# Reordering the tail of the expert pipeline: weight order, hidden and output phases, and hidden-state buffers for experts 14 and 15

A Trainium2 kernel in raw Bass, reviewed for correctness before it was run.

## The reference

~~~python
import jax, jax.numpy as jnp
from jax import lax
import numpy as np
D_MODEL = 1024
BATCH = 1
SEQ = 256
DEPTH = 1
DEC_BATCH = 1
DEC_SEQ = 256
PAST_LEN = 128
GRID_W = 64
NA_HEADS = 8
NA_HEAD_DIM = 64
NA_WIDTH = NA_HEADS * NA_HEAD_DIM
NA_ROWS = 8
NA_COLS = 16
NA_KEY_COLS = 2 * NA_COLS
SG_WIDTH = 512
SG_GROUPS = 4
SG_GROUP_DIM = SG_WIDTH // SG_GROUPS
SG_CHUNK = 128
CV_WIDTH = 512
CV_KERNEL = 31
IN_WIDTH = 3 * NA_WIDTH + 2 * SG_WIDTH + 2 * CV_WIDTH
SPLIT_POINTS = (NA_WIDTH, 2 * NA_WIDTH, 3 * NA_WIDTH, 3 * NA_WIDTH + SG_WIDTH,
                3 * NA_WIDTH + 2 * SG_WIDTH, 3 * NA_WIDTH + 2 * SG_WIDTH + CV_WIDTH)
N_BRANCH = 3
N_EXPERTS = 16
N_GROUPS = 4
EXPERTS_PER_GROUP = N_EXPERTS // N_GROUPS
TOP_K = 2
EXPERT_FF = 512
ALPHA = (2 * DEPTH) ** 0.25
BETA = (8 * DEPTH) ** -0.25
LN_EPS = 1e-5
NEG_INF = -1e30
kernel_name = "hybrid_na_sgmlp_conv_moe_encoder"
def layer_norm(x, g, b):
    xf = x.astype(jnp.float32)
    mu = jnp.mean(xf, axis=-1, keepdims=True)
    var = jnp.mean(jnp.square(xf - mu), axis=-1, keepdims=True)
    y = (xf - mu) * lax.rsqrt(var + LN_EPS) * g.astype(jnp.float32) + b.astype(jnp.float32)
    return y.astype(x.dtype)
def neighbourhood_attention(q, k, v, rpb):
    B, L, H, Dh = q.shape
    rows = L // GRID_W
    wr = min(NA_ROWS, rows)
    n_cb = GRID_W // NA_COLS
    r = np.arange(rows)
    key_rows = np.clip(r - wr // 2, 0, rows - wr)[:, None] + np.arange(wr)
    q_cols = np.arange(GRID_W).reshape(n_cb, NA_COLS)
    key_cols = (np.clip(q_cols[:, 0] - NA_COLS // 2, 0, GRID_W - NA_KEY_COLS)[:, None]
                + np.arange(NA_KEY_COLS))
    col_start = np.clip(q_cols - NA_COLS // 2, 0, GRID_W - NA_COLS)
    kc = key_cols[:, None, :]
    col_valid = (kc >= col_start[:, :, None]) & (kc < col_start[:, :, None] + NA_COLS)
    row_off = key_rows - r[:, None] + NA_ROWS - 1
    col_off = np.clip(kc - q_cols[:, :, None] + NA_COLS - 1, 0, 2 * NA_COLS - 2)
    bias = rpb.astype(jnp.float32)[:, row_off[:, None, None, :, None], col_off[None, :, :, None, :]]
    qg = q.reshape(B, rows, n_cb, NA_COLS, H, Dh)
    kg = k.reshape(B, rows, GRID_W, H, Dh)[:, key_rows[:, None, :, None], key_cols[None, :, None, :]]
    vg = v.reshape(B, rows, GRID_W, H, Dh)[:, key_rows[:, None, :, None], key_cols[None, :, None, :]]
    s = jnp.einsum('brjqhd,brjwkhd->bhrjqwk', qg * (Dh ** -0.5), kg).astype(jnp.float32) + bias
    s = jnp.where(col_valid[:, :, None, :], s, NEG_INF)
    p = jax.nn.softmax(s, axis=(-2, -1)).astype(v.dtype)
    o = jnp.einsum('bhrjqwk,brjwkhd->brjqhd', p, vg)
    return o.reshape(B, L, H * Dh)
def token_mixer(x, w_in, b_in, w_gate, b_gate, rpb, w_a_o, sg_ln_g, sg_ln_b, w_s, b_s, w_b_o,
                conv_w, conv_b, cv_ln_g, cv_ln_b, w_c_o, w_o, b_o):
    B, L, D = x.shape
    z = x @ w_in + b_in
    q, k, v, u_sg, v_sg, glu_a, glu_g = jnp.split(z, SPLIT_POINTS, axis=-1)
    hd = (B, L, NA_HEADS, NA_HEAD_DIM)
    a = neighbourhood_attention(q.reshape(hd), k.reshape(hd), v.reshape(hd), rpb) @ w_a_o
    u = jax.nn.gelu(u_sg)
    vs = layer_norm(jax.nn.gelu(v_sg), sg_ln_g, sg_ln_b)
    vs = vs.reshape(B, L // SG_CHUNK, SG_CHUNK, SG_GROUPS, SG_GROUP_DIM)
    sv = jnp.einsum('gts,bnsgc->bntgc', w_s, vs) + b_s.T[:, :, None]
    bb = (u * sv.reshape(B, L, SG_WIDTH)) @ w_b_o
    h = glu_a * jax.nn.sigmoid(glu_g)
    h = lax.conv_general_dilated(h, conv_w[:, None, :], window_strides=(1,), padding='SAME',
                                 dimension_numbers=('NWC', 'WIO', 'NWC'),
                                 feature_group_count=CV_WIDTH) + conv_b
    c = jax.nn.silu(layer_norm(h, cv_ln_g, cv_ln_b)) @ w_c_o
    g = jax.nn.sigmoid((x @ w_gate + b_gate).astype(jnp.float32)).astype(x.dtype)
    g = g.reshape(B, L, N_BRANCH, D)
    merged = g[:, :, 0] * a + g[:, :, 1] * bb + g[:, :, 2] * c
    return merged @ w_o + b_o
def grouped_moe(x, w_router, b_router, w_e1, w_e3, w_e2):
    B, L, D = x.shape
    xt = x.reshape(B * L, D)
    s = jax.nn.sigmoid((xt @ w_router).astype(jnp.float32))
    sb = (s + b_router.astype(jnp.float32)).reshape(-1, N_GROUPS, EXPERTS_PER_GROUP)
    group_score = lax.top_k(sb, TOP_K)[0].sum(-1)
    gmask = jnp.argmax(group_score, axis=-1)[:, None] == jnp.arange(N_GROUPS)
    masked = jnp.where(gmask[:, :, None], sb, -jnp.inf).reshape(-1, N_EXPERTS)
    _, idx = lax.top_k(masked, TOP_K)
    w = jnp.take_along_axis(s, idx, axis=-1)
    w = w / jnp.sum(w, axis=-1, keepdims=True)
    gates = jnp.sum(jax.nn.one_hot(idx, N_EXPERTS, dtype=jnp.float32) * w[..., None], axis=1).astype(x.dtype)
    y = jnp.zeros_like(xt)
    for e in range(N_EXPERTS):
        h = jax.nn.silu(xt @ w_e1[e]) * (xt @ w_e3[e])
        y = y + gates[:, e:e + 1] * (h @ w_e2[e])
    return y.reshape(B, L, D)
def run_trunk(x, emb_ln_g, emb_ln_b, w_in, b_in, w_gate, b_gate, rpb, w_a_o, sg_ln_g, sg_ln_b,
              w_s, b_s, w_b_o, conv_w, conv_b, cv_ln_g, cv_ln_b, w_c_o, w_o, b_o, ln1_g, ln1_b,
              w_router, b_router, w_e1, w_e3, w_e2, ln2_g, ln2_b):
    x = layer_norm(x, emb_ln_g, emb_ln_b)
    for l in range(DEPTH):
        m = token_mixer(x, w_in[l], b_in[l], w_gate[l], b_gate[l], rpb[l], w_a_o[l], sg_ln_g[l], sg_ln_b[l],
                        w_s[l], b_s[l], w_b_o[l], conv_w[l], conv_b[l], cv_ln_g[l], cv_ln_b[l], w_c_o[l],
                        w_o[l], b_o[l])
        x = layer_norm(ALPHA * x + m, ln1_g[l], ln1_b[l])
        f = grouped_moe(x, w_router, b_router, w_e1[l], w_e3[l], w_e2[l])
        x = layer_norm(ALPHA * x + f, ln2_g[l], ln2_b[l])
    return x
def setup_inputs(seed: int = 0) -> dict:
    key = jax.random.key(seed)
    ks = iter(jax.random.split(key, 40))
    def nrm(shape, scale):
        return jax.random.normal(next(ks), shape, jnp.float32) * scale
    D = D_MODEL
    x_prompt = nrm((BATCH, SEQ, D), 1.0)
    x_sample = nrm((DEC_BATCH, DEC_SEQ, D), 1.0)
    emb_ln_g = 1.0 + nrm((D,), 0.02)
    emb_ln_b = nrm((D,), 0.02)
    col_scale = jnp.concatenate([jnp.ones((2 * NA_WIDTH,), jnp.float32),
                                 jnp.full((NA_WIDTH,), BETA, jnp.float32),
                                 jnp.ones((2 * SG_WIDTH + 2 * CV_WIDTH,), jnp.float32)])
    w_in = nrm((DEPTH, D, IN_WIDTH), D ** -0.5) * col_scale
    b_in = nrm((DEPTH, IN_WIDTH), 0.02)
    w_gate = nrm((DEPTH, D, N_BRANCH * D), D ** -0.5)
    b_gate = nrm((DEPTH, N_BRANCH * D), 0.02)
    rpb = nrm((DEPTH, NA_HEADS, 2 * NA_ROWS - 1, 2 * NA_COLS - 1), 0.1)
    w_a_o = nrm((DEPTH, NA_WIDTH, D), NA_WIDTH ** -0.5)
    sg_ln_g = 1.0 + nrm((DEPTH, SG_WIDTH), 0.02)
    sg_ln_b = nrm((DEPTH, SG_WIDTH), 0.02)
    w_s = nrm((DEPTH, SG_GROUPS, SG_CHUNK, SG_CHUNK), 0.5 * SG_CHUNK ** -0.5)
    b_s = 1.0 + nrm((DEPTH, SG_GROUPS, SG_CHUNK), 0.01)
    w_b_o = nrm((DEPTH, SG_WIDTH, D), SG_WIDTH ** -0.5)
    conv_w = nrm((DEPTH, CV_KERNEL, CV_WIDTH), CV_KERNEL ** -0.5)
    conv_b = nrm((DEPTH, CV_WIDTH), 0.02)
    cv_ln_g = 1.0 + nrm((DEPTH, CV_WIDTH), 0.02)
    cv_ln_b = nrm((DEPTH, CV_WIDTH), 0.02)
    w_c_o = nrm((DEPTH, CV_WIDTH, D), CV_WIDTH ** -0.5)
    w_o = nrm((DEPTH, D, D), BETA * D ** -0.5)
    b_o = nrm((DEPTH, D), 0.02)
    ln1_g = 1.0 + nrm((DEPTH, D), 0.02)
    ln1_b = nrm((DEPTH, D), 0.02)
    w_router = nrm((D, N_EXPERTS), D ** -0.5)
    b_router = nrm((N_EXPERTS,), 0.01)
    w_e1 = nrm((DEPTH, N_EXPERTS, D, EXPERT_FF), D ** -0.5)
    w_e3 = nrm((DEPTH, N_EXPERTS, D, EXPERT_FF), D ** -0.5)
    w_e2 = nrm((DEPTH, N_EXPERTS, EXPERT_FF, D), BETA * EXPERT_FF ** -0.5)
    ln2_g = 1.0 + nrm((DEPTH, D), 0.02)
    ln2_b = nrm((DEPTH, D), 0.02)
    return {"x_prompt": x_prompt, "x_sample": x_sample, "emb_ln_g": emb_ln_g, "emb_ln_b": emb_ln_b,
            "w_in": w_in, "b_in": b_in, "w_gate": w_gate, "b_gate": b_gate, "rpb": rpb, "w_a_o": w_a_o,
            "sg_ln_g": sg_ln_g, "sg_ln_b": sg_ln_b, "w_s": w_s, "b_s": b_s, "w_b_o": w_b_o,
            "conv_w": conv_w, "conv_b": conv_b, "cv_ln_g": cv_ln_g, "cv_ln_b": cv_ln_b, "w_c_o": w_c_o,
            "w_o": w_o, "b_o": b_o, "ln1_g": ln1_g, "ln1_b": ln1_b, "w_router": w_router,
            "b_router": b_router, "w_e1": w_e1, "w_e3": w_e3, "w_e2": w_e2, "ln2_g": ln2_g, "ln2_b": ln2_b}
def reference(x_prompt, x_sample, emb_ln_g, emb_ln_b, w_in, b_in, w_gate, b_gate, rpb, w_a_o,
              sg_ln_g, sg_ln_b, w_s, b_s, w_b_o, conv_w, conv_b, cv_ln_g, cv_ln_b, w_c_o, w_o, b_o,
              ln1_g, ln1_b, w_router, b_router, w_e1, w_e3, w_e2, ln2_g, ln2_b):
    weights = (emb_ln_g, emb_ln_b, w_in, b_in, w_gate, b_gate, rpb, w_a_o, sg_ln_g, sg_ln_b,
               w_s, b_s, w_b_o, conv_w, conv_b, cv_ln_g, cv_ln_b, w_c_o, w_o, b_o, ln1_g, ln1_b,
               w_router, b_router, w_e1, w_e3, w_e2, ln2_g, ln2_b)
    y_prompt = run_trunk(x_prompt, *weights)
    y_sample = run_trunk(x_sample, *weights)
    return (y_prompt, y_sample)
_drawn_inputs = setup_inputs
def setup_inputs(seed=0):
    import zlib
    import numpy as np
    out = dict(_drawn_inputs(seed))
    spreads = {}
    factors = {'b_gate': 4.28,
     'rpb': 3.386,
     'sg_ln_g': 8.0,
     'sg_ln_b': 6.225,
     'b_s': 4.319,
     'cv_ln_g': 3.726,
     'cv_ln_b': 3.226,
     'ln2_g': 2.932,
     'ln2_b': 2.769}
    for name, (base, spread) in spreads.items():
        noise = np.random.default_rng([zlib.crc32(name.encode()), seed]).standard_normal(out[name].shape)
        drawn = base * np.exp(spread * noise) if base else spread * noise
        out[name] = __import__('jax').numpy.asarray(drawn.astype(out[name].dtype))
    for name, factor in factors.items():
        out[name] = (out[name] * factor).astype(out[name].dtype)
    return out
~~~

## The kernel before

This version passed the check below.

Parts that the change does not touch are left out, as marked.

~~~python
from contextlib import ExitStack
import concourse.bass as bass
from concourse import mybir
P = 128
F32 = mybir.dt.float32
F32R = mybir.dt.float32r
I32 = mybir.dt.int32
ALU = mybir.AluOpType
ACT = mybir.ActivationFunctionType
AX = mybir.AxisListType
D = 1024
DC = D // P
T = 512
TT = T // P
SEQ = 256
W = 512
WC = W // P
GRID = 64
ROWS = SEQ // GRID
QCOLS = 16
KCOLS = 32
WINDOW = (0, 8, 24, 32)
PATTERN = (0, 1, 1, 2)
SHIFT = (0, -8, -16)
TAPS = 31
HALO = TAPS // 2
EXPERTS = 16
SLOTS = 128
FF = 512
ALPHA = 2.0 ** 0.25
EPS = 1e-5
QSCALE = 64 ** -0.5
RAW = 6
MORE = 6
RING = RAW + 3 * MORE
SPLIT = 3
M_SPLIT = 4
M_AHEAD = M_SPLIT - 1
UNIT = 1024
C_IDENT, C_BEFORE, C_IOTA, C_ONES = 0, 128, 256, 384
C_TOKEN = 512
C_HIGHER = 516
C_MASK = 532
C_ALL = C_MASK + 3 * KCOLS
V_IN, V_GATE, V_CONVB, V_CVG, V_CVB, V_EMBG, V_EMBB = 0, 28, 52, 56, 60, 64, 72
V_LN1G, V_LN1B, V_ALL = 80, 88, 96
U_GLU, U_V, U_VSG, U_QK, U_USG = 0, 8, 12, 16, 24
U_MERGE = 28
U_LAST = U_MERGE + 24
U_WO = U_LAST + 12
R_CONV = 2
U_MOE = U_WO + 8
U_OVER = U_MOE + 12 * EXPERTS
class Banks:
# ... lines 55 to 58 left out
    def loop(self, times, units, uses):
        used, full = list(self.used), list(self.full)
        for name, bank, unit in uses:
            self.at[name] = [bank, used[bank], full[bank], unit, units]
            used[bank] += 1
            full[bank] += unit is None
        for name, bank, _ in uses:
            self.at[name] += [used[bank] - self.used[bank], full[bank] - self.full[bank]]
        self.used = [a + (b - a) * times for a, b in zip(self.used, used)]
        self.full = [a + (b - a) * times for a, b in zip(self.full, full)]
def plan_banks():
# ... lines 70 to 107 left out
    for n in range(2):
        for t in range(TT):
            b.use(("mixed", n, t), 4 * n + t, U_WO + 4 * n + 3 if n == 0 or t == TT - 1 else None)
    b.use("router_bias", 3)
    for t in range(TT):
# ... lines 113 to 116 left out
    return b
M_H1, M_H3, M_Y, M_XT, M_HT, M_INFO = 0, 1, 2, 4, 6, 7
def encoder_layer(nc, A, out_prompt, out_sample):
    banks = plan_banks()
    ctx = ExitStack()
    m_used, m_full = list(banks.used), list(banks.full)
    def sem(name):
        return ctx.enter_context(nc.semaphore(name))
    x0_dram = nc.dram_tensor("x0_scratch", (T, D), F32).ap()
    v_dram = nc.dram_tensor("v_scratch", (T, W), F32).ap()
    rpb_dram = nc.dram_tensor("rpb_scratch", (QCOLS, A["rpb"].shape[1] * A["rpb"].shape[2] * A["rpb"].shape[3]),
                              F32).ap()
    x1_dram = nc.dram_tensor("x1_scratch", (T, D), F32).ap()
    y_dram = nc.dram_tensor("y_scratch", (2 * T, D), F32).ap()
    def sb(stack, name, shape, dt=F32):
        return stack.enter_context(nc.sbuf_tensor(name, [P] + shape, dt))
# ... lines 133 to 247 left out
    slot_none = sb(moe, "slot_none", [1])
    slot_info = sb(moe, "slot_info", [2, 2])
    slot_kept = sb(moe, "slot_kept", [2, 2])
    w_hi_more = sb(moe, "w_hi_more", [M_SPLIT - SPLIT, UNIT], F32R)
    w_lo_more = sb(moe, "w_lo_more", [M_SPLIT - SPLIT, UNIT], F32R)
    xg = sb(moe, "xg", [2, D])
    xgT_hi = sb(moe, "xgT_hi", [2, DC, SLOTS], F32R)
    xgT_lo = sb(moe, "xgT_lo", [2, DC, SLOTS], F32R)
    h_silu = sb(moe, "h_silu", [FF])
    h = sb(moe, "h", [FF])
    hT_hi = sb(moe, "hT_hi", [4, SLOTS], F32R)
    hT_lo = sb(moe, "hT_lo", [4, SLOTS], F32R)
    y = sb(moe, "y", [2, D])
    raw_late = sb(moe, "raw_late", [MORE, UNIT])
    psum = [ctx.enter_context(nc.psum_tensor(f"bank{b}", [P, 512], F32)) for b in range(8)]
# ... lines 263 to 317 left out
    scaled = sem("scaled")
    x1_ready = [sem(f"x1_ready{t}") for t in range(TT)]
    x1_stored = sem("x1_stored")
    router_scaled = sem("router_scaled")
    selected = sem("selected")
    routed = sem("routed")
    flag_ready = sem("flag_ready")
    onehot_ready = sem("onehot_ready")
    token_ready = sem("token_ready")
    rows_ready = sem("rows_ready")
    gathered = [sem(f"gathered{q}") for q in range(2)]
    xg_hi = sem("xg_hi")
    hT_hi_done = sem("hT_hi_done")
    y_stored = [sem(f"y_stored{q}") for q in range(2)]
    all_stored = sem("all_stored")
    lower_stored = sem("lower_stored")
    first_loaded = [sem(f"first_loaded{t}") for t in range(TT)]
    second_loaded = [sem(f"second_loaded{t}") for t in range(TT)]
    y_summed = sem("y_summed")
    final_step = sem("final_step")
    last_centred = sem("last_centred")
    out_ready = sem("out_ready")
    out_stored = sem("out_stored")
    def nth(j, per=0, i=None):
        return j if i is None or not per else i * per + j
    def bank(name):
        return psum[banks.at[name][0]]
    def filled(name, i=None):
        b, _, full, unit, units, _, more = banks.at[name]
        if unit is None:
            return psum_full[b], nth(full + 1, more, i)
        return unit_used, nth(unit + 1, units, i)
    def empty(name, i=None):
        b, used, _, _, _, more, _ = banks.at[name]
        return psum_free[b], nth(used, more, i)
    def drained(name, i=None):
        b, used, _, _, _, more, _ = banks.at[name]
        return psum_free[b], nth(used + 1, more, i)
    def frees(name):
        return psum_free[banks.at[name][0]]
    def fills(name):
        return psum_full[banks.at[name][0]]
    def ring_slot(j):
        return (j - U_MOE) % RING if j < U_OVER else (j - U_OVER) % (RING // 2)
    def raw_slot(j):
        if j < U_MOE:
            return raw[:, j % RAW, :]
        s = ring_slot(j)
        return (raw_more, raw, raw_late, raw_rows)[s // MORE][:, s % MORE, :]
    def raw_there(j, per=0, i=None):
# ... lines 368 to 370 left out
        before = U_MOE // RAW if s // MORE == 1 else 0
        if j < U_OVER:
            turn, ring = (j - U_MOE) // RING, RING
        else:
            turn, ring = (U_OVER - U_MOE) // RING + (j - U_OVER) // (RING // 2), RING // 2
        at = s % MORE if s // MORE == 1 else RAW + (s if s < MORE else s - RAW)
        return raw_loaded[at], nth(16 * (before + turn + 1), 16 * per // ring, i)
# ... lines 378 to 419 left out
    def _(sp):
        def load(j, source, n, per=0, i=None):
            if RAW <= j < U_MOE:
                sp.wait_ge(lo_cast, nth(j - RAW + 1, per, i))
            if U_MOE + MORE <= j < U_MOE + 2 * MORE or j >= U_OVER:
                sp.wait_ge(lo_cast, nth(j - RAW - MORE + 1, per, i))
            elif j >= U_MOE + RING:
# ... lines 427 to 437 left out
        for t in range(TT):
            x = (A["x_prompt"], A["x_sample"])[t // 2][0]
            sp.dma_start(x_in[:, t, :], x[tokens_of(t % 2), :]).then_inc(x_loaded[t], 16)
        copy, heads, table_row = rpb_dram.shape[1], A["rpb"].shape[2] * A["rpb"].shape[3], A["rpb"].shape[3]
        def load_bias(h2, hp, qr):
            for pat, j in ((0, 0), (1, 1), (2, 3)):
                at = (2 * hp + h2) * heads + (7 - qr) * table_row + 15 + SHIFT[pat]
                source = bass.AP(tensor=rpb_dram.tensor, offset=rpb_dram.offset + at,
                                 ap=[[copy - 1, QCOLS], [table_row, ROWS], [1, KCOLS]])
                rows = slice(64 * h2 + QCOLS * qr, 64 * h2 + QCOLS * (qr + 1))
                sp.dma_start(bias[rows, hp, j, :].rearrange("p (r c) -> p r c", r=ROWS), source).then_inc(
# ... lines 449 to 486 left out
        for n in range(2):
            for k in range(4):
                load(U_WO + 4 * n + k, w_o[:, 2 * k:2 * k + 2, n * 512:(n + 1) * 512], 512)
        def load_expert(kind, j, e, per=0, i=None):
            for k in range(4):
                if kind == 2:
                    source = w_e2[:, e, 2 * (k % 2):2 * (k % 2) + 2, (k // 2) * 512:(k // 2 + 1) * 512]
                else:
                    source = (w_e1 if kind == 1 else w_e3)[:, e, 2 * k:2 * k + 2, :]
                if i is not None:
                    source = source.rearrange("p e c n -> p (e c) n")
                load(j + k, source, 512, per, i)
        load_expert(1, U_MOE, 0)
        load_expert(3, U_MOE + 4, 0)
        load_expert(1, U_MOE + 8, 1)
        load_expert(2, U_MOE + 12, 0)
        load_expert(3, U_MOE + 16, 1)
        load_expert(1, U_MOE + 20, 2)
        with sp.Fori(0, 6) as i:
            for q in range(2):
                j = U_MOE + 24 + 12 * q
                load_expert(2, j, bass.ds(i * 2 + (q + 1), 1), 24, i)
                load_expert(3, j + 4, bass.ds(i * 2 + (q + 2), 1), 24, i)
                load_expert(1, j + 8, bass.ds(i * 2 + (q + 3), 1), 24, i)
        j = U_MOE + 24 + 12 * 12
        load_expert(2, j, 13)
        load_expert(3, j + 4, 14)
        load_expert(1, j + 8, 15)
        load_expert(2, j + 12, 14)
        load_expert(3, j + 16, 15)
        load_expert(2, j + 20, 15)
        def load_first():
            for t in range(TT):
                sp.dma_start(y_first[:, t, :], y_dram[tokens_of(t), :]).then_inc(first_loaded[t], 16)
        sp.wait_ge(flag_ready, 1)
        with sp.register("over_sp") as reg:
            sp.reg_load(reg, overflow[0:1, 0:1])
            with sp.If(sp.snap(reg) > 0):
                with sp.Fori(0, EXPERTS) as e:
                    for b in range(3):
                        j = U_OVER + 12 * b
                        load_expert(1, j, bass.ds(e, 1), 36, e)
                        load_expert(3, j + 4, bass.ds(e, 1), 36, e)
                        load_expert(2, j + 8, bass.ds(e, 1), 36, e)
                sp.wait_ge(all_stored, 1)
                load_first()
            with sp.Else():
                sp.wait_ge(lower_stored, 1)
                load_first()
        sp.wait_ge(all_stored, 1)
        for t in range(TT):
            sp.dma_start(y_second[:, t, :], y_dram[T + t * P:T + (t + 1) * P, :]).then_inc(second_loaded[t], 16)
        for t in range(TT):
# ... lines 540 to 544 left out
    def _(act):
# ... lines 546 to 554 left out
        def cast_hi(j, per=0, i=None):
# ... lines 556 to 560 left out
            elif j >= SPLIT:
                act.wait_ge(unit_used, nth(j - SPLIT + 1, per, i))
            act.copy(hi_slot(j), raw_slot(j)).then_inc(hi_cast, 1)
        for t in range(TT):
            act.wait_ge(rstd_ready, t + 1)
# ... lines 566 to 568 left out
        for c in range(DC + 1):
# ... lines 570 to 575 left out
            if c % 2:
                act.wait_ge(x0T_full, c)
                act.copy(xT_hi[:, c - 1, :], conv[:, (c - 1) % WC, :]).then_inc(x0T_hi_act, 1)
            if c == 1:
                cast_hi(1)
# ... lines 581 to 605 left out
        def copy_probsT(g):
            act.wait_ge(*filled(("probsT", g)))
            if g:
                act.wait_ge(*filled(("attended", g - 1)))
            act.copy(probsT[:], bank(("probsT", g))[:]).then_inc(frees(("probsT", g)), 1)
        def split_attended(g):
            act.wait_ge(*filled(("attended", g)))
            for h2 in range(2):
                rows = slice(64 * h2, 64 * h2 + 64)
                o = act.copy(attended_in(branch_hi[0], g, rows), attended_out(g, h2, rows))
            o.then_inc(attn_hi, 1)
        def gated_chunk_hi(c):
            act.wait_ge(gated, c + 1)
            act.copy(branch_hi[1][:, c, :], tmp[:, c % 2, :]).then_inc(gated_hi, 1)
        for u in range(U_MERGE + 1):
            if u < U_MERGE:
# ... lines 622 to 628 left out
            if u > U_USG:
                gated_chunk_hi(u - U_USG - 1)
            if u < U_V and u % 2:
                glu(u // 2)
            if U_QK <= u < U_USG:
# ... lines 634 to 648 left out
        def open_gate(r, n, d):
            if n < 2 and r:
                act.wait_ge(*drained(("branch", r - 1, n, d)))
            elif n == 2 and r < 2:
                act.wait_ge(*drained(("branch", 3, r, d)))
            elif n == 2:
# ... lines 655 to 659 left out
        def merged_hi_rows(r):
            for c in (2 * r, 2 * r + 1):
                act.wait_ge(merged_ready, c + 1)
                act.copy(mT_hi[:, c, :], merged[:, c, :]).then_inc(merged_hi, 1)
        for r in range(4):
            for n in range(2):
# ... lines 666 to 668 left out
                cast_hi(u + 3)
                if r == R_CONV + 1 and n == 0:
                    for c in range(WC):
                        act.wait_ge(conv_scaled, c + 1)
# ... lines 673 to 675 left out
                cast_hi(u + 4)
                if r == R_CONV + 1 and n == 0:
                    for c in range(WC):
                        act.wait_ge(conv_silu, c + 1)
                        act.copy(branch_hi[2][:, c, :], conv[:, c, :]).then_inc(conv_hi, 1)
                if r == R_CONV and n == 0:
                    for c in range(WC):
                        act.wait_ge(centred, c + 1)
                        act.activation(squares[c], conv[:, c, :], ACT.Square).then_inc(squared, 1)
                if r == R_CONV and n == 1:
                    act.wait_ge(*drained("conv_var"))
                    act.activation(conv_rstd, conv_vare, ACT.Sqrt).then_inc(conv_root, 1)
# ... lines 688 to 708 left out
        def copy_x1T(t):
            for half in range(2):
                name = ("x1T", t, half)
                act.wait_ge(*filled(name))
                act.copy(x1T[:, 4 * half:4 * half + 4, tokens_of(t)],
                         bank(name)[:].rearrange("p (c n) -> p c n", c=4)).then_inc(frees(name), 1)
        normalise(0)
        normalise(1)
        copy_x1T(0)
        normalise(2)
        copy_x1T(1)
        normalise(3)
        cast_hi(U_MOE)
        copy_x1T(2)
        cast_hi(U_MOE + 1)
        copy_x1T(3)
        act.wait_ge(*filled("router"))
        act.activation(r_s[:].rearrange("p t g e -> p (t g e)"), bank("router")[:, 0:TT * EXPERTS],
                       ACT.Sigmoid).then_inc(frees("router"), 1)
        cast_hi(U_MOE + 2)
        cast_hi(U_MOE + 3)
        def split_xg(n, q):
            for half in range(2):
                act.wait_ge(*m_filled(M_XT + half, n))
                act.copy(xgT_hi[:, q, 4 * half:4 * half + 4, :],
                         psum[M_XT + half][:].rearrange("p (c n) -> p c n", c=4)).then_inc(xg_hi, 1)
        def silu(unit, n, h_before=None):
            act.wait_ge(unit_used, unit + 1)
            if h_before is not None:
                act.wait_ge(*m_drained(M_H3, h_before))
            act.activation(h_silu[:], psum[M_H1][:], ACT.Silu).then_inc(psum_free[M_H1], 1)
        def split_hT(n):
            act.wait_ge(*m_filled(M_HT, n))
            act.copy(hT_hi[:].rearrange("p c n -> p (c n)"), psum[M_HT][:]).then_inc(hT_hi_done, 1)
        def scale_y(unit, n, q, half):
            act.wait_ge(unit_used, unit + 1)
            act.wait_ge(rows_ready, n + 1)
            act.activation(y[:, q, half * 512:(half + 1) * 512], psum[M_Y + half][:], ACT.Copy,
                           scale=slot_gate[:, q:q + 1]).then_inc(psum_free[M_Y + half], 1)
        def expert(n, q, j, per=0, i=None):
            for k in range(12):
                if j + k + M_AHEAD < U_OVER:
                    cast_hi(j + k + M_AHEAD, per, i)
                if k == 1:
                    split_xg(n + 1, 1 - q)
                if k == 5:
                    split_hT(n)
                if k == 7:
                    silu(nth(j + 7, per, i), n + 1, n)
                if k == 9:
                    scale_y(nth(j + 9, per, i), n, q, 0)
                if k == 11:
                    scale_y(nth(j + 11, per, i), n, q, 1)
        split_xg(0, 0)
        for u in range(U_MOE + TT, U_MOE + 4 + M_AHEAD):
            cast_hi(u)
        silu(U_MOE + 3, 0)
        with act.Fori(0, 7) as i:
            for q in range(2):
                expert(i * 2 + q, q, U_MOE + 4 + 12 * q, 24, i)
        expert(14, 0, U_MOE + 4 + 12 * 14)
        j = U_MOE + 4 + 12 * 15
        for k in range(8):
            if j + k + M_AHEAD < U_OVER:
                cast_hi(j + k + M_AHEAD)
            if k == 3:
                split_hT(15)
            if k == 5:
                scale_y(j + 5, 15, 1, 0)
            if k == 7:
                scale_y(j + 7, 15, 1, 1)
        act.wait_ge(flag_ready, 1)
        with act.register("over_act") as reg:
            act.reg_load(reg, overflow[0:1, 0:1])
            with act.If(act.snap(reg) > 0):
                with act.Fori(0, EXPERTS) as e:
                    for b in range(3):
                        n, j = e * 3 + (EXPERTS + b), U_OVER + 12 * b
                        split_xg(n, 0)
                        for k in range(4):
                            cast_hi(j + k, 36, e)
                        silu(nth(j + 3, 36, e), n)
                        for k in range(4, 8):
                            cast_hi(j + k, 36, e)
                        split_hT(n)
                        for k in range(8, 12):
                            cast_hi(j + k, 36, e)
                            if k % 2:
                                scale_y(nth(j + k, 36, e), n, 0, (k - 8) // 2)
                act.nop()
            with act.Else():
                act.nop()
        for t in range(TT - 2):
            act.wait_ge(rstd_ready, 10 + t)
# ... lines 803 to 805 left out
    def _(dve):
        steps = [0, 0, None]
        def step(k=1):
            steps[0] += k
            return steps[0] if steps[2] is None else steps[2] * steps[1] + steps[0]
        def cast_lo(j, per=0, i=None):
            dve.wait_ge(hi_cast, nth(j, per, i))
            dve.tensor_tensor(lo_slot(j), raw_slot(j), hi_slot(j).bitcast(F32),
# ... lines 814 to 838 left out
        for c in range(DC):
# ... lines 840 to 847 left out
            if c == 1:
                cast_lo(1)
        dve.wait_ge(*drained("vectors"))
        last = {0: 0, 1: 0}
        conv_steps = WC * (TAPS + 1)
        def convolve(start, end):
            for n in range(start, min(end, conv_steps)):
# ... lines 855 to 870 left out
                else:
                    dve.wait_ge(dve_step, last[k % 2])
                    sum_ = odd if k % 2 else even
                    o = dve.scalar_tensor_tensor(out=sum_, in0=shifted, scalar=conv_col[:, k, c:c + 1], in1=sum_,
                                                 op0=ALU.mult, op1=ALU.add)
                o.then_inc(dve_step, 1)
                last[k % 2] = step()
        def glu(c):
            dve.wait_ge(*filled(("glu_a", c)))
# ... lines 880 to 919 left out
        for u in range(U_MERGE + 1):
            if u < U_MERGE:
                cast_lo(u + 2)
            if 19 <= u < 27:
                divide_probs(u - 19)
            if 21 <= u < 29:
                split_attended(u - 21)
            if u > U_USG:
                gated_chunk_lo(u - U_USG - 1)
            if u < U_V and u % 2:
                glu(u // 2)
            if u == 1:
# ... lines 932 to 1032 left out
        for r in range(4):
            for n in range(2):
                u = U_MERGE + 6 * r + 3 * n
                cast_lo(u + 2)
                convolve(done, done + 4)
                done += 4
                if r == R_CONV and n == 0:
                    dve.wait_ge(conv_ready, WC)
                    sum_chunks([conv[:, c, :] for c in range(WC)])
                if r == R_CONV and n == 1:
                    dve.wait_ge(squared, WC)
                    sum_chunks(squares)
                if r == R_CONV + 1 and n == 0:
                    scale_conv()
                cast_lo(u + 3)
                convolve(done, done + 4)
                done += 4
                cast_lo(u + 4)
                if r == R_CONV:
                    variance() if n else centre()
                if r == R_CONV + 1 and n == 0:
                    for c in range(WC):
                        dve.wait_ge(conv_hi, c + 1)
# ... lines 1056 to 1062 left out
        for r in range(4):
            u = U_LAST + 3 * r
            cast_lo(u + 2)
            if r == 0:
                dve.wait_ge(dve_step, step(0))
            cast_lo(u + 3)
            if r:
                merged_lo_rows(r - 1)
            cast_lo(u + 4)
            weigh(r, 2)
        merged_lo_rows(3)
# ... lines 1074 to 1086 left out
        for u in range(U_WO + 2, U_MOE):
            cast_lo(u)
            if u == U_WO + 4:
                dve.wait_ge(x0_reloaded, 16 * TT)
# ... lines 1091 to 1137 left out
        dve.wait_ge(router_scaled, 4)
        cast_lo(U_MOE)
        by_expert = [TT, EXPERTS]
        tokens = token.unsqueeze(2).to_broadcast([P] + by_expert)
# ... lines 1142 to 1147 left out
        dve.tensor_copy(info[..., 0], tokens).then_inc(dve_step, 1)
        cast_lo(U_MOE + 1)
        dve.wait_ge(dve_step, step(6))
        dve.wait_ge(*drained("router"))
# ... lines 1152 to 1189 left out
        def make_onehot(e, q, b=0):
            slot = position[:, :, e if isinstance(e, int) else bass.ds(e, 1)]
            slot = slot.unsqueeze(2) if isinstance(e, int) else slot
            dve.scalar_tensor_tensor(out=onehot[:, q], in0=slot.to_broadcast([P, TT, SLOTS]), scalar=float(b * SLOTS),
                                     in1=iota_one[:].unsqueeze(1).to_broadcast([P, TT, SLOTS]),
                                     op0=ALU.subtract, op1=ALU.is_equal).then_inc(onehot_ready, 1)
        def slot_tokens(n, q, gathers, lists=None, keep=True):
            dve.wait_ge(*m_filled(M_INFO, n))
            if gathers is not None:
                dve.wait_ge(gathered[q], gathers * 16)
            if lists is not None:
                dve.wait_ge(rows_ready, lists)
            if keep:
                dve.tensor_copy(slot_kept[:, q, :], slot_info[:, q, :]).then_inc(dve_step, 1)
                dve.wait_ge(dve_step, step())
            dve.tensor_scalar(slot_none[:], psum[M_INFO][:, 1:2], 0.0, 65536.0, ALU.is_equal, ALU.mult).then_inc(
                dve_step, 1)
            dve.wait_ge(dve_step, step())
            dve.tensor_tensor(slot_token[:, q:q + 1], slot_none[:], psum[M_INFO][:, 0:1], ALU.add).then_inc(
                token_ready, 1)
            dve.scalar_tensor_tensor(out=slot_info[:, q, 0:1], in0=slot_none[:], scalar=-1.0,
                                     in1=psum[M_INFO][:, 1:2], op0=ALU.add, op1=ALU.add)
            dve.tensor_reduce(slot_info[:, q, 1:2], psum[M_INFO][:, 2:4], AX.X, ALU.add).then_inc(
                psum_free[M_INFO], 1)
        def slot_rows(n, q, scatters, source):
            dve.wait_ge(*m_drained(M_INFO, n))
            if scatters is not None:
                dve.wait_ge(y_stored[q], scatters * 16)
            dve.tensor_copy(slot_row[:, q:q + 1], source[:, q, 0:1])
            dve.tensor_copy(slot_gate[:, q:q + 1], source[:, q, 1:2]).then_inc(rows_ready, 1)
        def split_xg(n, q):
            for half in range(2):
                dve.wait_ge(xg_hi, n * 2 + (half + 1))
                part_of = (slice(None), q, slice(4 * half, 4 * half + 4))
                dve.tensor_tensor(xgT_lo[part_of], psum[M_XT + half][:].rearrange("p (c n) -> p c n", c=4),
                                  xgT_hi[part_of].bitcast(F32), ALU.subtract).then_inc(psum_free[M_XT + half], 1)
        def gate_h(unit, n):
            dve.wait_ge(unit_used, unit + 1)
            dve.wait_ge(*m_drained(M_H1, n))
            dve.tensor_tensor(h[:], h_silu[:], psum[M_H3][:], ALU.mult).then_inc(psum_free[M_H3], 1)
        def split_hT(n):
            dve.wait_ge(hT_hi_done, n + 1)
            dve.tensor_tensor(hT_lo[:].rearrange("p c n -> p (c n)"), psum[M_HT][:],
                              hT_hi[:].rearrange("p c n -> p (c n)").bitcast(F32),
                              ALU.subtract).then_inc(psum_free[M_HT], 1)
        make_onehot(0, 0)
        dve.wait_ge(dve_step, step())
        make_onehot(1, 1)
        slot_tokens(0, 0, None, keep=False)
        dve.tensor_reduce(most[:], bank("position")[:, 64:80], AX.X, ALU.max).then_inc(frees("position"), 1)
        slot_tokens(1, 1, None, keep=False)
        dve.wait_ge(*drained("position"))
        dve.tensor_scalar(overflow[:], most[:], float(SLOTS), None, ALU.is_gt).then_inc(flag_ready, 1)
        cast_lo(U_MOE + 2)
        cast_lo(U_MOE + 3)
        make_onehot(2, 0)
        split_xg(0, 0)
        for u in range(U_MOE + TT, U_MOE + 4 + M_AHEAD):
            cast_lo(u)
        slot_tokens(2, 0, 1)
        def expert(n, q, j, scatters, more=True, per=0, i=None):
            last = isinstance(n, int) and n == EXPERTS - 1
            for k in range(8 if last else 12):
                if j + k + M_AHEAD < U_OVER:
                    cast_lo(j + k + M_AHEAD, per, i)
                if k == 1 and not last:
                    split_xg(n + 1, 1 - q)
                if k == 3:
                    gate_h(nth(j + 3, per, i), n)
                    if last:
                        split_hT(n)
                if k == 5 and not last:
                    split_hT(n)
                if k == 7 and more:
                    make_onehot(n + 3, 1 - q)
                if k == (3 if last else 7):
                    kept = i is not None or n < EXPERTS - 2
                    slot_rows(n, q, scatters, slot_kept if kept else slot_info)
                if k == 10 and more:
                    slot_tokens(n + 3, 1 - q, nth(q + 1, 1, i) if i is not None else (n + 3) // 2,
                                None if scatters is None else n)
        expert(0, 0, U_MOE + 4, None)
        expert(1, 1, U_MOE + 16, None)
        with dve.Fori(0, 5) as i:
            base = steps[0]
            steps[1:] = 4, i
            for q in range(2):
                expert(i * 2 + (2 + q), q, U_MOE + 4 + 12 * q, i + 1, True, 24, i + 1)
            assert steps[0] - base == 4
        steps[:] = base + 20, 0, None
        for n in range(12, EXPERTS):
            expert(n, n % 2, U_MOE + 4 + 12 * n, n // 2, n == 12)
        with dve.register("over_dve") as reg:
            dve.reg_load(reg, overflow[0:1, 0:1])
            with dve.If(dve.snap(reg) > 0):
                with dve.Fori(0, EXPERTS) as e:
                    base = steps[0]
                    steps[1:] = 3, e
                    for b in range(3):
                        n, j = e * 3 + (EXPERTS + b), U_OVER + 12 * b
                        make_onehot(e, 0, b + 1)
                        slot_tokens(n, 0, e * 3 + (EXPERTS // 2 + b), n, False)
                        slot_rows(n, 0, e * 3 + (EXPERTS // 2 + b), slot_info)
                        split_xg(n, 0)
                        for k in range(8):
                            cast_lo(j + k, 36, e)
                        gate_h(nth(j + 7, 36, e), n)
                        split_hT(n)
                        for k in range(8, 12):
                            cast_lo(j + k, 36, e)
                    assert steps[0] - base == 3
                dve.nop()
            with dve.Else():
                dve.nop()
        for t in range(TT):
            dve.wait_ge(first_loaded[t], 16)
# ... lines 1306 to 1432 left out
    def _(pe):
# ... lines 1434 to 1445 left out
        def features(j, outs, x_hi, x_lo, per=0, i=None):
# ... lines 1447 to 1455 left out
            o.then_inc(unit_used, 1)
        def tokens(j, k, last, outs, x_hi, x_lo, choose, per=0, i=None):
            pe.wait_ge(lo_cast, nth(j + 1, per, i))
            hi, lo = unit_of(hi_slot(j), 512), unit_of(lo_slot(j), 512)
            for t, out in enumerate(outs):
                for c in range(2):
                    o = three(out, choose(x_hi[:, 2 * k + c, :], t), choose(x_lo[:, 2 * k + c, :], t), hi[:, c, :],
                              lo[:, c, :], k == 0 and c == 0, last and c == 1)
            o.then_inc(unit_used, 1)
        def scores(g):
# ... lines 1466 to 1571 left out
        def merge(u, r, n):
            for d in range(2):
                features(u + d, [("gate", r, n, d)], xT_hi, xT_lo)
            if r == R_CONV and n < 2:
                conv_var() if n else conv_mean()
            if n == 0:
# ... lines 1578 to 1595 left out
        def mix_out(t):
            name = ("mixed", 1, t)
            for k in range(1, 4):
# ... lines 1599 to 1601 left out
                for c in range(2):
                    o = three(bank(name)[:], in_row(mT_hi[:, 2 * k + c, :], t), in_row(mT_lo[:, 2 * k + c, :], t),
                              hi[:, c, :], lo[:, c, :], False, k == 3 and c == 1)
            if t < TT - 1:
                o.then_inc(fills(name), 1)
# ... lines 1607 to 1653 left out
        def slots(n, e, q):
            pe.wait_ge(onehot_ready, n + 1)
            pe.wait_ge(*m_empty(M_INFO, n))
            for t in range(TT):
                row = info[:, t, e, :] if isinstance(e, int) else info[:, t, bass.ds(e, 1), :].rearrange(
                    "p e k -> p (e k)")
                o = pe.matmul(psum[M_INFO][:, 0:4], onehot[:, q, t, :], row, start=t == 0, stop=t == TT - 1)
            o.then_inc(psum_full[M_INFO], 1)
        def turn_xg(n, q, gathers):
            pe.wait_ge(gathered[q], gathers * 16 + 16)
            for half in range(2):
                pe.wait_ge(*m_empty(M_XT + half, n))
                for k in range(4):
                    c = 4 * half + k
                    o = pe.transpose(psum[M_XT + half][:, k * P:(k + 1) * P], xg[:, q, c * P:(c + 1) * P], ident)
                o.then_inc(psum_full[M_XT + half], 1)
        def hidden(b, n, q, j, k, per=0, i=None):
            if k == 0:
                pe.wait_ge(*m_empty(b, n))
                for half in range(2):
                    pe.wait_ge(*m_drained(M_XT + half, n))
            tokens(j, k, k == 3, [psum[b][:]], xgT_hi[:, q], xgT_lo[:, q], lambda x, t: x, per, i)
        def turn_h(n):
            pe.wait_ge(*m_empty(M_HT, n))
            pe.wait_ge(*m_drained(M_H3, n))
            for k in range(4):
                o = pe.transpose(psum[M_HT][:, k * P:(k + 1) * P], h[:, k * P:(k + 1) * P], ident)
            o.then_inc(psum_full[M_HT], 1)
        def output(n, j, k, per=0, i=None):
            if k == 0:
                pe.wait_ge(*m_drained(M_HT, n))
            if k % 2 == 0:
                pe.wait_ge(*m_empty(M_Y + k // 2, n))
            tokens(j, k % 2, k % 2 == 1, [psum[M_Y + k // 2][:]], hT_hi, hT_lo, lambda x, t: x, per, i)
        pe.wait_ge(routed, 1)
        slots(0, 0, 0)
        slots(1, 1, 1)
        turn_xg(0, 0, 0)
        for k in range(4):
            hidden(M_H1, 0, 0, U_MOE + k, k)
        slots(2, 2, 0)
        def expert(n, q, j, gathers, more=True, per=0, i=None):
            for k in range(4):
                hidden(M_H3, n, q, j + k, k, per, i)
                if k == 1:
                    turn_xg(n + 1, 1 - q, gathers)
            for k in range(4):
                hidden(M_H1, n + 1, 1 - q, j + 4 + k, k, per, i)
                if k == 1:
                    turn_h(n)
            for k in range(4):
                output(n, j + 8 + k, k, per, i)
                if k == 1 and more:
                    slots(n + 3, n + 3, 1 - q)
        with pe.Fori(0, 6) as i:
            for q in range(2):
                expert(i * 2 + q, q, U_MOE + 4 + 12 * q, i + q, True, 24, i)
        for n in (12, 13, 14):
            expert(n, n % 2, U_MOE + 4 + 12 * n, (n + 1) // 2, n == 12)
        j = U_MOE + 4 + 12 * 15
        for k in range(4):
            hidden(M_H3, 15, 1, j + k, k)
        turn_h(15)
        for k in range(4):
            output(15, j + 4 + k, k)
        pe.wait_ge(flag_ready, 1)
        with pe.register("over_pe") as reg:
            pe.reg_load(reg, overflow[0:1, 0:1])
            with pe.If(pe.snap(reg) > 0):
                with pe.Fori(0, EXPERTS) as e:
                    for b in range(3):
                        n, j = e * 3 + (EXPERTS + b), U_OVER + 12 * b
                        slots(n, e, 0)
                        turn_xg(n, 0, e * 3 + (EXPERTS // 2 + b))
                        for k in range(4):
                            hidden(M_H1, n, 0, j + k, k, 36, e)
                        for k in range(4):
                            hidden(M_H3, n, 0, j + 4 + k, k, 36, e)
                        turn_h(n)
                        for k in range(4):
                            output(n, j + 8 + k, k, 36, e)
                pe.nop()
            with pe.Else():
                pe.nop()
    moe.close()
    ctx.close()
_INS = ["x_prompt", "x_sample", "emb_ln_g", "emb_ln_b", "w_in", "b_in", "w_gate", "b_gate", "rpb", "w_a_o",
        "sg_ln_g", "sg_ln_b", "w_s", "b_s", "w_b_o", "conv_w", "conv_b", "cv_ln_g", "cv_ln_b", "w_c_o", "w_o", "b_o",
# ... lines 1742 to 1759 left out
def kernel(**inputs):
# ... lines 1761 to 1766 left out
    for name in _INS + ["consts"]:
        a = constants() if name == "consts" else _np.ascontiguousarray(inputs[name])
        arrays[f"in_{name}_dram"] = a
        args[name] = nc.dram_tensor(f"in_{name}_dram", a.shape, _mybir.dt.from_np(a.dtype), kind="ExternalInput").ap()
    outs = [nc.dram_tensor(f"out_{i}_dram", (1, SEQ, D), F32, kind="ExternalOutput").ap() for i in range(2)]
# ... lines 1772 to 1775 left out
~~~

## The change

The last expert has no successor whose matmuls can cover the gating, transpose and hi/lo split of its hidden state, so TensorE waits there. The change computes both hidden halves of expert 15 before the output of expert 14, so that expert 14's output matmuls cover that wait. The final weight loads are reordered to match. Expert 15's transposed hidden state goes into half of the idle gathered-token slot 0, because expert 14's hidden state is still being read at that time.

~~~diff
--- before.py
+++ after.py
@@ -337,8 +337,9 @@
     final_step = sem("final_step")
     last_centred = sem("last_centred")
     out_ready = sem("out_ready")
     out_stored = sem("out_stored")
+    last_hT_hi, last_hT_lo = xgT_hi[:, 0, 0:4, :], xgT_lo[:, 0, 0:4, :]
     def nth(j, per=0, i=None):
         return j if i is None or not per else i * per + j
     def bank(name):
         return psum[banks.at[name][0]]
@@ -511,10 +512,10 @@
         j = U_MOE + 24 + 12 * 12
         load_expert(2, j, 13)
         load_expert(3, j + 4, 14)
         load_expert(1, j + 8, 15)
-        load_expert(2, j + 12, 14)
-        load_expert(3, j + 16, 15)
+        load_expert(3, j + 12, 15)
+        load_expert(2, j + 16, 14)
         load_expert(2, j + 20, 15)
         def load_first():
             for t in range(TT):
                 sp.dma_start(y_first[:, t, :], y_dram[tokens_of(t), :]).then_inc(first_loaded[t], 16)
@@ -736,11 +737,11 @@
             act.wait_ge(unit_used, unit + 1)
             if h_before is not None:
                 act.wait_ge(*m_drained(M_H3, h_before))
             act.activation(h_silu[:], psum[M_H1][:], ACT.Silu).then_inc(psum_free[M_H1], 1)
-        def split_hT(n):
+        def split_hT(n, hT_hi=hT_hi[:]):
             act.wait_ge(*m_filled(M_HT, n))
-            act.copy(hT_hi[:].rearrange("p c n -> p (c n)"), psum[M_HT][:]).then_inc(hT_hi_done, 1)
+            act.copy(hT_hi.rearrange("p c n -> p (c n)"), psum[M_HT][:]).then_inc(hT_hi_done, 1)
         def scale_y(unit, n, q, half):
             act.wait_ge(unit_used, unit + 1)
             act.wait_ge(rows_ready, n + 1)
             act.activation(y[:, q, half * 512:(half + 1) * 512], psum[M_Y + half][:], ACT.Copy,
@@ -765,19 +766,27 @@
         silu(U_MOE + 3, 0)
         with act.Fori(0, 7) as i:
             for q in range(2):
                 expert(i * 2 + q, q, U_MOE + 4 + 12 * q, 24, i)
-        expert(14, 0, U_MOE + 4 + 12 * 14)
-        j = U_MOE + 4 + 12 * 15
-        for k in range(8):
+        j = U_MOE + 4 + 12 * 14
+        for k in range(20):
             if j + k + M_AHEAD < U_OVER:
                 cast_hi(j + k + M_AHEAD)
-            if k == 3:
-                split_hT(15)
+            if k == 1:
+                split_xg(15, 1)
             if k == 5:
-                scale_y(j + 5, 15, 1, 0)
+                split_hT(14)
             if k == 7:
-                scale_y(j + 7, 15, 1, 1)
+                silu(j + 7, 15, 14)
+            if k == 13:
+                scale_y(j + 13, 14, 0, 0)
+                split_hT(15, last_hT_hi)
+            if k == 15:
+                scale_y(j + 15, 14, 0, 1)
+            if k == 17:
+                scale_y(j + 17, 15, 1, 0)
+            if k == 19:
+                scale_y(j + 19, 15, 1, 1)
         act.wait_ge(flag_ready, 1)
         with act.register("over_act") as reg:
             act.reg_load(reg, overflow[0:1, 0:1])
             with act.If(act.snap(reg) > 0):
@@ -1226,12 +1235,12 @@
         def gate_h(unit, n):
             dve.wait_ge(unit_used, unit + 1)
             dve.wait_ge(*m_drained(M_H1, n))
             dve.tensor_tensor(h[:], h_silu[:], psum[M_H3][:], ALU.mult).then_inc(psum_free[M_H3], 1)
-        def split_hT(n):
+        def split_hT(n, hT_hi=hT_hi[:], hT_lo=hT_lo[:]):
             dve.wait_ge(hT_hi_done, n + 1)
-            dve.tensor_tensor(hT_lo[:].rearrange("p c n -> p (c n)"), psum[M_HT][:],
-                              hT_hi[:].rearrange("p c n -> p (c n)").bitcast(F32),
+            dve.tensor_tensor(hT_lo.rearrange("p c n -> p (c n)"), psum[M_HT][:],
+                              hT_hi.rearrange("p c n -> p (c n)").bitcast(F32),
                               ALU.subtract).then_inc(psum_free[M_HT], 1)
         make_onehot(0, 0)
         dve.wait_ge(dve_step, step())
         make_onehot(1, 1)
@@ -1247,25 +1256,21 @@
         for u in range(U_MOE + TT, U_MOE + 4 + M_AHEAD):
             cast_lo(u)
         slot_tokens(2, 0, 1)
         def expert(n, q, j, scatters, more=True, per=0, i=None):
-            last = isinstance(n, int) and n == EXPERTS - 1
-            for k in range(8 if last else 12):
+            for k in range(12):
                 if j + k + M_AHEAD < U_OVER:
                     cast_lo(j + k + M_AHEAD, per, i)
-                if k == 1 and not last:
+                if k == 1:
                     split_xg(n + 1, 1 - q)
                 if k == 3:
                     gate_h(nth(j + 3, per, i), n)
-                    if last:
-                        split_hT(n)
-                if k == 5 and not last:
+                if k == 5:
                     split_hT(n)
                 if k == 7 and more:
                     make_onehot(n + 3, 1 - q)
-                if k == (3 if last else 7):
-                    kept = i is not None or n < EXPERTS - 2
-                    slot_rows(n, q, scatters, slot_kept if kept else slot_info)
+                if k == 7:
+                    slot_rows(n, q, scatters, slot_kept)
                 if k == 10 and more:
                     slot_tokens(n + 3, 1 - q, nth(q + 1, 1, i) if i is not None else (n + 3) // 2,
                                 None if scatters is None else n)
         expert(0, 0, U_MOE + 4, None)
@@ -1276,10 +1281,27 @@
             for q in range(2):
                 expert(i * 2 + (2 + q), q, U_MOE + 4 + 12 * q, i + 1, True, 24, i + 1)
             assert steps[0] - base == 4
         steps[:] = base + 20, 0, None
-        for n in range(12, EXPERTS):
+        for n in (12, 13):
             expert(n, n % 2, U_MOE + 4 + 12 * n, n // 2, n == 12)
+        j = U_MOE + 4 + 12 * 14
+        for k in range(17):
+            if j + k + M_AHEAD < U_OVER:
+                cast_lo(j + k + M_AHEAD)
+            if k == 1:
+                split_xg(15, 1)
+            if k == 3:
+                gate_h(j + 3, 14)
+            if k == 5:
+                split_hT(14)
+            if k == 7:
+                slot_rows(14, 0, 7, slot_info)
+            if k == 11:
+                gate_h(j + 11, 15)
+            if k == 13:
+                split_hT(15, last_hT_hi, last_hT_lo)
+                slot_rows(15, 1, 7, slot_info)
         with dve.register("over_dve") as reg:
             dve.reg_load(reg, overflow[0:1, 0:1])
             with dve.If(dve.snap(reg) > 0):
                 with dve.Fori(0, EXPERTS) as e:
@@ -1678,9 +1700,9 @@
             pe.wait_ge(*m_drained(M_H3, n))
             for k in range(4):
                 o = pe.transpose(psum[M_HT][:, k * P:(k + 1) * P], h[:, k * P:(k + 1) * P], ident)
             o.then_inc(psum_full[M_HT], 1)
-        def output(n, j, k, per=0, i=None):
+        def output(n, j, k, per=0, i=None, hT_hi=hT_hi, hT_lo=hT_lo):
             if k == 0:
                 pe.wait_ge(*m_drained(M_HT, n))
             if k % 2 == 0:
                 pe.wait_ge(*m_empty(M_Y + k // 2, n))
@@ -1707,16 +1729,27 @@
                     slots(n + 3, n + 3, 1 - q)
         with pe.Fori(0, 6) as i:
             for q in range(2):
                 expert(i * 2 + q, q, U_MOE + 4 + 12 * q, i + q, True, 24, i)
-        for n in (12, 13, 14):
+        for n in (12, 13):
             expert(n, n % 2, U_MOE + 4 + 12 * n, (n + 1) // 2, n == 12)
-        j = U_MOE + 4 + 12 * 15
+        j = U_MOE + 4 + 12 * 14
         for k in range(4):
-            hidden(M_H3, 15, 1, j + k, k)
-        turn_h(15)
+            hidden(M_H3, 14, 0, j + k, k)
+            if k == 1:
+                turn_xg(15, 1, 7)
         for k in range(4):
-            output(15, j + 4 + k, k)
+            hidden(M_H1, 15, 1, j + 4 + k, k)
+            if k == 1:
+                turn_h(14)
+        for k in range(4):
+            hidden(M_H3, 15, 1, j + 8 + k, k)
+        for k in range(4):
+            output(14, j + 12 + k, k)
+            if k == 1:
+                turn_h(15)
+        for k in range(4):
+            output(15, j + 16 + k, k, 0, None, last_hT_hi, last_hT_lo)
         pe.wait_ge(flag_ready, 1)
         with pe.register("over_pe") as reg:
             pe.reg_load(reg, overflow[0:1, 0:1])
             with pe.If(pe.snap(reg) > 0):
~~~

## The check

The check is the build for the chip, then a run in the instruction-level simulator with its race detector on. The run must end, and the outputs must be finite and agree with the reference within bounds. The ways it can end:

A. it passes
B. a data race: two accesses to the same memory (SBUF, PSUM or DRAM) that nothing orders, a PSUM bank conflict among them
C. a semaphore race: a wait that different increments can meet, or an increment or clear that is not ordered with a wait and can change what the wait sees
D. deadlock or hang: instructions wait on each other for ever, whether the build finds the cycle, the simulator stops, or the run times out
E. NaN or inf turns up in an output or on the way
F. wrong values: finite, but they differ from the reference by more than the check allows
G. a read of memory that was never written or still holds another tile's data, or an access out of bounds
H. the build refuses the kernel: no space, an operand or instruction that the hardware rules do not allow, or a check of the builder such as low-precision accumulation
I. the chip stops the program with an error

## The review, before the run

Write j = U_MOE+172, so U_OVER = j+20.

**Weight units.** SP now loads w3[14] at j..j+3, w1[15] at j+4, w3[15] at j+8, w2[14] at j+12 and w2[15] at j+16. PE consumes `hidden(M_H3, 14…)`, `hidden(M_H1, 15…)`, `hidden(M_H3, 15…)`, `output(14, j + 12 + k, k)` and `output(15, j + 16 + k…)`. Each unit meets its own weights. Ring slots and load waits depend only on the unit index, so they are unchanged.

**Casts.** Expert 13 ends with the cast of j+2. The tail casts j+3 to j+19, since the guard stops after k=16. DVE's `range(17)` and ACT's `range(20)` both cover that, with none doubled or missing.

**Aliased buffer (most delicate visible change).** `last_hT_hi`/`last_hT_lo` are chunks 0..3 of xgT slot 0.
- The last readers of slot 0 are expert 14's H3 matmuls, ending at unit j+3.
- ACT writes it in `split_hT(15, last_hT_hi)` after `m_filled(M_HT, 15)`. That is raised by `turn_h(15)`, which PE issues after unit j+13.
- DVE's earlier read in `split_xg(14)` precedes expert 14's H1, through `m_drained(M_XT + half, n)`.
- DVE writes the lo part after `hT_hi_done` reaches 16.
- `output(15)` reads it after `m_drained(M_HT, 15)`.
- On overflow, `split_xg(16, 0)` rewrites slot 0 only after `turn_xg(16)`, which PE issues after `output(15)`.

`output(14)` reads the ordinary hT, which expert 15 no longer writes.

**h and h_silu.** `gate_h(j + 11, 15)` overwrites h after unit j+11, and `turn_h(14)` ran after j+5. `silu(j + 7, 15, 14)` waits for `m_drained(M_H3, 14)`, so gate_h(14) has read h_silu.

**PSUM.**
- H3 of 15 waits for gate_h(14), at DVE k=3.
- H1 of 15 waits for silu(14), done in the last ACT loop trip.
- `turn_h(15)` waits for DVE's split of 14 and for gate_h(15).
- M_Y of 15 waits for scale_y of 14, half by half. Fill and drain order per bank is still 14 then 15.

**Deadlock.**
- ACT's cast at step k waits for unit j+k-1 under the four-slot split; part of that function is not shown.
- At k=13 ACT casts j+16, then waits for unit j+13 and for turn_h(15). PE needs cast_lo(j+13), from DVE k=10, and gate_h(15), from k=11. Both precede DVE's wait at k=13.
- ACT's `scale_y(j + 13, 14…)` needs rows_ready 15, given at DVE k=7.
- Units j+14 to j+16 are already cast when ACT and DVE meet at k=13, so PE continues. No cycle is found.

**Slot lists and counts.**
- Expert 14 uses slot_info[:, 0] and expert 15 uses slot_info[:, 1], as before. Experts 12 and 13 still use slot_kept.
- `slot_rows(…, 7, …)` waits for 112 on y_stored: seven scatters per parity, experts 0..12 and 1..13.
- `turn_xg(15, 1, 7)` waits for 128, the eighth gather on slot 1.
- The dve_step count does not move, because the tail takes no steps.

**Shapes and types.** The slice has shape [128, 4, 128] in F32R, like hT, and merging `c n` is contiguous. Indexing an AP in `tokens` already happens with `xgT_hi[:, q]`. The default arguments bind outer names correctly. No SBUF is added, and each accumulation keeps its terms and order.

**Least trust.** The final stage and the definition of y_first are not shown. SP loads y_first after lower_stored, which may be while `output(15)` still reads slot 0. y_first needs 16 KiB per partition and slot 0 of one xgT tensor holds 4 KiB, so it cannot fit in that slot alone; that it does not overlap slot 0 is likely but not shown. If y_first shares raw ring space, scatter 14 now follows unit j+15 instead of j+11, which only adds ordering. Final-stage scratch placed on xgT before all_stored would race, but nothing visible suggests it.

A 0.91, B 0.03, C 0.01, D 0.02, E 0.003, F 0.015, G 0.004, H 0.006, I 0.002.

Forecast: A.

## The result

The version passed the check. It also gave the right result on a Trainium2 chip.

## An earlier try

An earlier version of this change deadlocked:

~~~text
DeadlockException: Deadlock detected!
simulate(): machine quiescent with 17 timeline(s) still parked — deadlock:
  core 0 I-1640: parked on SemWait { wait: SyncWait { sync_type: semaphore, id: 138, ant_name: Some("unit_used"), wait_mode: sem_ge_imm, wait_value: Some(264), wait_reg: None }, receive_overhead_ns: 4 }
  core 0 I-3727: parked on SemWait { wait: SyncWait { sync_type: semaphore, id: 220, ant_name: Some("second_loaded0"), wait_mode: sem_ge_imm, wait_value: Some(16), wait_reg: None }, receive_overhead_ns: 11 }
  core 0 I-3957: parked on SemWait { wait: SyncWait { sync_type: semaphore, id: 150, ant_name: Some("psum_free3"), wait_mode: sem_ge_imm, wait_value: Some(36), wait_reg: None }, receive_overhead_ns: 8 }
  core 0 I-7206: parked on DeviceAcquire { device: Engine { engine: PE, component: WAIT_STAGE }, role: OTHER, parts: DeviceParts { mask: 65535, mode: 0 } }
  core 0 I-7206: parked on SemWait { wait: SyncWait { sync_type: semaphore, id: 137, ant_name: Some("lo_cast"), wait_mode: sem_ge_imm, wait_value: Some(264), wait_reg: None }, receive_overhead_ns: 29 }
[cut]
~~~

From that version to this one:

~~~diff
--- before.py
+++ after.py
@@ -1279,19 +1279,19 @@
             base = steps[0]
             steps[1:] = 4, i
             for q in range(2):
                 expert(i * 2 + (2 + q), q, U_MOE + 4 + 12 * q, i + 1, True, 24, i + 1)
             assert steps[0] - base == 4
         steps[:] = base + 20, 0, None
         for n in (12, 13):
             expert(n, n % 2, U_MOE + 4 + 12 * n, n // 2, n == 12)
         j = U_MOE + 4 + 12 * 14
-        for k in range(16):
+        for k in range(17):
             if j + k + M_AHEAD < U_OVER:
                 cast_lo(j + k + M_AHEAD)
             if k == 1:
                 split_xg(15, 1)
             if k == 3:
                 gate_h(j + 3, 14)
             if k == 5:
                 split_hT(14)
             if k == 7:
~~~

## Why

**The numbers.** The constants give `U_MOE` = 72, `U_OVER` = 264 and j = `U_MOE + 4 + 12 * 14` = 244, so the tail holds units 244 to 263. Unit 263 is the last one `output(15, j + 16 + k, …)` uses.

**Cast counts, the place the earlier try decides.** Expert 13 starts at unit 232, and its step k=11 casts unit 246. The tail must cast 247 to 263, which is 17 steps with `M_AHEAD` = 3. `for k in range(17):` on DVE does this. ACT's `range(20)` does the same, since its guard stops casting after k=16.

The earlier try had `for k in range(16):` on DVE and stopped at unit 262. In code order, PE's last unit before `pe.wait_ge(flag_ready, 1)` waits in `tokens` for `lo_cast` at `nth(j + 1, per, i)`, which is 264. The missing increment belonged at DVE step k=16, after the k=13 work. DVE's loop ended before that step, and without overflow no later `cast_lo` follows, so there was no cycle, only a wait with no producer.

The message shows `lo_cast` parked at 264. It shows `unit_used` at 264 too, the value of ACT's `scale_y(j + 19, 15, 1, 1)`. `psum_free3` is bank `M_Y + 1`, which that call frees. `second_loaded0` depends on SP's load after `all_stored`. The code of the `psum_free3` waiter and part of that bank's earlier use are left out, so its value of 36 cannot be recounted here; a wait for that call would belong to the same chain. The diff between the tries is this one number, and the new version passes.

**The borrowed buffer.** `last_hT_hi` and `last_hT_lo` lie in slot 0 of xgT. Its last earlier readers are the H3 matmuls of expert 14, ending at unit 247. ACT writes it after `act.wait_ge(*m_filled(M_HT, n))`, raised by `turn_h(15)`, which PE issues after unit 257. The Trainium skill's page "TensorE: Matmul & The Clock Gate" says matmuls complete in program order, so those reads are over. DVE writes the lo half after `hT_hi_done` reaches 16, and `output(15)` starts after `m_drained(M_HT, n)`.

Had expert 15 kept the ordinary hT, ACT could have overwritten it while units 258 and 259 of `output(14)` still read it. That is not run.

**Meeting at k=13.** ACT and DVE both reach expert 15's split there. ACT first waits for unit 257, whose lo cast DVE issued at k=10, and for `rows_ready` 15, given at DVE k=7. `turn_h(15)` needs `gate_h(j + 11, 15)`, at DVE k=11. All come before DVE's wait for `hT_hi_done`. Putting DVE's split ahead of `gate_h` of expert 15 would close a cycle; that is not run.

**Weights.** SP loads w3 of 15 at `j + 12` of its own count (unit 252) and w2 of 14 at unit 256, matching PE's `hidden(M_H3, 15, …)` at 252 and `output(14, …)` at 256. Both kinds have the same unit size, so keeping SP's old load order with the new PE order would give wrong values without a hang; not run.

**Reused h, h_silu and slot lists.** `gate_h(15)` writes h after unit 255, past `turn_h(14)`. `silu(j + 7, 15, 14)` waits until `gate_h` of 14 has freed M_H3. Experts 14 and 15 read `slot_info`, which nothing rewrites before their `slot_rows`.

**Not settled.** Whether the run took the overflow branch is not shown. The final stage's buffers and the gather and scatter code are left out; for them the race detector's pass is the evidence.

## On a chip

The chip gave the right result, which agrees with the simulator for the branch and inputs that ran. A simulator pass alone does not show the chip's timing. The Trainium skill's page "VectorE: DVE Perf Modes" reports that a Vector instruction can read stale data from the one just before it when no semaphore separates them; whether the race detector flags that case is not shown. That rests on the skill page and the reported chip run; whether the chip run covered the overflow branch is not shown.

## The review in hindsight

The forecast was right. The deciding step was "The tail casts j+3 to j+19, since the guard stops after k=16. DVE's `range(17)` and ACT's `range(20)` both cover that". It counted from expert 13's last cast to the last unit before `U_OVER`, on both engines, and that is the number the earlier try had wrong by one.

The deadlock paragraph was also sound: it put the k=13 waits of ACT and DVE after the casts and the gate that PE needs.

It called the aliased buffer the most delicate visible change and gave the cast count three short sentences. The alias needed its ordering check, but the fault that really occurred lay in the count.

## What to carry to other kernels

When a software-pipelined tail is unrolled and lengthened, recount every look-ahead producer on each engine: the last index produced must equal the last index consumed, and a loop bound must include the steps that only produce. A missing increment that no later one makes up for parks the consumer for ever, and engines that wait on that consumer park too, so look for the earliest wait with no producer left. When two phases are overlapped, check also that the buffer the first phase still reads is not the one the second fills.
